# Two-layer network: state-space mixing, windowed and strided attention, feed-forward blocks

A Trainium2 kernel in Tile, and a series of changes to it. Each change is traced through the code, then its result is given.

The first layer turns a state-space recurrence into matrix products: `taps` and `build_m` form a local operator `mt` for chunks of four tokens, `inject` places chunk inputs in `sts`, `scan` carries the state over 64 chunks on VectorE, and `y_local` with `y_state` sum both parts in PSUM. A gated linear unit, two feed-forward blocks and one attention block follow, each fed mainly by `block`, which streams weight chunks by DMA, splits them into `hi` and `lo` parts on ScalarE and VectorE, and issues three matmuls per token half. In `s5_glu` the wrappers `T`, `A`, `G` and `W` keep the instructions issued through them in program order. Waits between engines come from the recorded reads and writes of each tile. The PSUM pools `ps_mm`, `ps_tr` and `ps_ms` hold four, two and two slots, which together are the eight banks.

## The inputs

The reference program's inputs, by name, type and shape:

~~~text
x: float32 [1, 256, 2048]
mix_norm: float32 [2, 2048]
ffn_norm: float32 [2, 2048]
ssm_a_re: float32 [1, 128, 64]
ssm_a_im: float32 [1, 128, 64]
ssm_log_dt: float32 [1, 128]
ssm_b_re: float32 [1, 128, 64, 16]
ssm_b_im: float32 [1, 128, 64, 16]
ssm_c_re: float32 [1, 128, 16, 64]
ssm_c_im: float32 [1, 128, 16, 64]
ssm_d: float32 [1, 2048]
w_glu: float32 [1, 2048, 4096]
kv_norm: float32 [2048]
w_kv: float32 [2048, 4096]
k_norm: float32 [128]
w_q: float32 [1, 2048, 6144]
q_norm: float32 [1, 3, 128]
w_o: float32 [1, 2048, 2048]
w_gate_up: float32 [2, 2048, 11264]
w_down: float32 [2, 5632, 2048]
~~~

## The kernel

This version passes the check below.

~~~python
import itertools
import math
from contextlib import ExitStack
import numpy as np
import concourse.bacc as bacc
import concourse.bass as bass
import concourse.tile as tile
from concourse import bass_utils, mybir
from concourse._compat import with_exitstack
FP32 = mybir.dt.float32
F32R = mybir.dt.float32r
I32 = mybir.dt.int32
AF = mybir.ActivationFunctionType
ALU = mybir.AluOpType
AX = mybir.AxisListType
PSUM = bass.MemoryType.PSUM
P = 128
D = 2048
SEQ = 256
KT = 16
DFF = 5632
NF = DFF // 512
NH = 16
HD = 128
NG = 3
GI = 16
NS = 64
EPS = 1e-6
SM_SCALE = float(HD) ** -0.5
BIG = 1e30
MAGIC = 12582912.0
LOG2E = 1.4426950408889634
LN2_HI = 0.693359375
LN2_LO = -2.12194440e-4
TWO_PI_1 = 6.28125
TWO_PI_2 = 0.0019350051879882812
TWO_PI_3 = 2.0 * math.pi - TWO_PI_1 - TWO_PI_2
SIN_C = [-1.66666666e-01, 8.33333133e-03, -1.98408945e-04, 2.75266386e-06, -2.39095852e-08]
COS_C = [-4.99999995e-01, 4.16666407e-02, -1.38884035e-03, 2.47618853e-05, -2.60770891e-07]
EXP_C = [1.0 / math.factorial(k) for k in range(8)]
NW = 14
LEAD = 16
class InOrder:
    def __init__(self, tc, engine):
        self.tc, self.engine = tc, engine
    def __getattr__(self, name):
        call = getattr(self.engine, name)
        return lambda *a, **k: self.tc.keep_in_program_order(call(*a, **k))
class Net:
    def __init__(self, ctx, tc, io):
        self.ctx, self.tc, self.nc, self.io = ctx, tc, tc.nc, io
        nc = self.nc
        self.const = ctx.enter_context(tc.tile_pool(name="const", bufs=1))
        self.xres = ctx.enter_context(tc.tile_pool(name="xres", bufs=2))
        self.act = ctx.enter_context(tc.tile_pool(name="act", bufs=6))
        self.ps_mm = ctx.enter_context(tc.tile_pool(name="ps_mm", bufs=4, space=PSUM))
        self.ps_tr = ctx.enter_context(tc.tile_pool(name="ps_tr", bufs=2, space=PSUM))
        self.ps_ms = ctx.enter_context(tc.tile_pool(name="ps_ms", bufs=2, space=PSUM))
        self.ident = self.const.tile([P, P], FP32, name="ident")
        self.mhalf = self.const.tile([P, 8], FP32, name="mhalf")
        nc.gpsimd.memset(self.mhalf, -0.5)
        self.now, self.todo = 0, {}
    def alloc_x(self):
        t = [self.xres.tile([P, 4, 512], FP32, name="xr", tag="xr") for _ in range(2)]
        self.x = [[t[th][:, nb] for nb in range(4)] for th in range(2)]
    def act_tile(self):
        return self.act.tile([P, 8, 2, SEQ], F32R, name="actt", tag="actt")
    def act_raw(self, shape):
        return self.act.tile(shape, FP32, name="actr", tag="actt")
    def open_weights(self):
        tc = self.tc
        self.wraw = self.ctx.enter_context(tc.tile_pool(name="wraw", bufs=3, side="right", reuse_waits="tile"))
        self.wsp = self.ctx.enter_context(tc.tile_pool(name="wsp", bufs=3, side="right", reuse_waits="tile"))
    def load_chunk(self, src):
        raw = self.wraw.tile([P, 4, 512], FP32, name="raw")
        self.nc.sync.dma_start(out=raw, in_=src)
        return raw
    def split(self, raw, half, scalar=None, vector=None):
        r = raw[:, 2 * half:2 * half + 2]
        hi = self.wsp.tile([P, 2, 512], F32R, name="whi")
        lo = self.wsp.tile([P, 2, 512], F32R, name="wlo")
        (scalar or self.nc.scalar).copy(out=hi, in_=r)
        (vector or self.nc.vector).tensor_tensor(out=lo, in0=r, in1=hi.bitcast(FP32), op=ALU.subtract)
        return [(hi[:, k], lo[:, k]) for k in range(2)]
    def warm(self, n, src, tensor):
        ps = self.ps_tr.tile([P, P], FP32, name="tr")
        for _ in range(n):
            tensor.matmul(ps, lhsT=src, rhs=src, start=True, stop=True)
    def open_block(self, n):
        return [[self.ps_mm.tile([P, 512], FP32, name="mm") for _ in range(2)], 0, n]
    def products(self, blk, ws, lhs, tensor=None):
        ps, k, n = blk
        matmul = (tensor or self.nc.tensor).matmul
        for hi, lo in ws:
            a = lhs[k]
            for th in range(2):
                ts = slice(th * P, (th + 1) * P)
                matmul(ps[th], lhsT=a[:, 0, ts], rhs=hi, start=(k == 0), stop=False)
                matmul(ps[th], lhsT=a[:, 0, ts], rhs=lo, start=False, stop=False)
                matmul(ps[th], lhsT=a[:, 1, ts], rhs=hi, start=False, stop=(k == n - 1))
            k += 1
        blk[1] = k
    def feed(self, blk, src, lhs):
        raw = self.load_chunk(src)
        for ws in [self.split(raw, half) for half in range(2)]:
            self.products(blk, ws, lhs)
            for f in self.todo.pop(self.now, ()):
                f()
            self.now += 1
    def defer(self, n, f):
        self.todo.setdefault(self.now + n, []).append(f)
    def flush(self):
        for t in sorted(self.todo):
            for f in self.todo.pop(t):
                f()
    def block(self, srcs, lhs):
        blk = self.open_block(4 * len(srcs))
        for src in srcs:
            self.feed(blk, src, lhs)
        return blk[0]
    def residual(self, nb, ps, dst=None):
        nc = self.nc
        for th in range(2):
            nc.vector.tensor_tensor(out=(self.x[th][nb] if dst is None else dst[th]),
                                    in0=self.x[th][nb], in1=ps[th], op=ALU.add)
    def stats_begin(self):
        self.ss = [self.const.tile([P, 4], FP32, name=f"ss{th}", tag=f"ss{th}", bufs=2) for th in range(2)]
    def stats(self, work, nb):
        nc = self.nc
        for th in range(2):
            junk = work.tile([P, 512], FP32, name="junk")
            nc.scalar.activation(out=junk, in_=self.x[th][nb], func=AF.Square,
                                 accum_out=self.ss[th][:, nb:nb + 1])
    def stats_end(self):
        nc = self.nc
        rs = []
        for th in range(2):
            m = self.const.tile([P, 1], FP32, name=f"m{th}", tag=f"m{th}", bufs=2)
            r = self.const.tile([P, 1], FP32, name=f"r{th}", tag=f"r{th}", bufs=2)
            nc.vector.tensor_reduce(out=m, in_=self.ss[th], axis=AX.X, op=ALU.add)
            nc.vector.tensor_scalar(out=m, in0=m, scalar1=1.0 / D, scalar2=EPS, op0=ALU.mult, op1=ALU.add)
            nc.gpsimd.tensor_tensor(out=r, in0=m, in1=self.mhalf[:, 0:1], op=ALU.pow)
            rs.append(r)
        return rs
    def xT_part(self, nb, sets):
        nc = self.nc
        for kp in range(2):
            ps = self.ps_tr.tile([P, 2, SEQ], FP32, name="tr")
            for k in range(2):
                for th in range(2):
                    c = (2 * kp + k) * P
                    nc.tensor.transpose(out=ps[:, k, th * P:(th + 1) * P], in_=self.x[th][nb][:, c:c + P],
                                        identity=self.ident)
            for k in range(2):
                kt = 4 * nb + 2 * kp + k
                for gains, lhs in sets:
                    a, g = lhs[kt], gains[:, kt:kt + 1]
                    nc.scalar.activation(out=a[:, 0], in_=ps[:, k], func=AF.Copy, scale=g)
                    nc.vector.scalar_tensor_tensor(out=a[:, 1], in0=ps[:, k], scalar=g,
                                                   in1=a[:, 0].bitcast(FP32), op0=ALU.mult, op1=ALU.subtract)
    def new_lhs(self):
        t = [self.act_tile() for _ in range(2)]
        return [t[k // 8][:, k % 8] for k in range(KT)]
    def gain_tile(self, name):
        t = self.const.tile([P, KT], FP32, name=name)
        self.nc.sync.dma_start(out=t, in_=self.io[name])
        return t
    def s5_glu(self):
        tc, nc, io = self.tc, self.nc, self.io
        late = tc.alloc_tile_pool(name="s5late", bufs=1)
        early = tc.alloc_tile_pool(name="s5early", bufs=1, side="right")
        V = nc.vector
        T, A, G, W = (InOrder(tc, e) for e in (nc.tensor, nc.scalar, nc.gpsimd, nc.vector))
        xc = self.act_raw([P, 32, 2, 4, GI])
        spp = early.tile([P, 3, 64], FP32, name="spp")
        nc.sync.dma_start(out=spp, in_=io["sp"])
        ds = late.tile([P, 2, 64], FP32, name="ds")
        dmask = late.tile([P, GI], FP32, name="dmask")
        nc.sync.dma_start(out=ds, in_=io["dsk"])
        nc.sync.dma_start(out=dmask, in_=io["dmask"])
        pairs = early.tile([P, P], FP32, name="pairs")
        nc.sync.dma_start(out=pairs, in_=io["pairs"])
        for q in range(2):
            nc.sync.dma_start(out=xc[:, 16 * q:16 * q + 16], in_=io["x_c"][:, 16 * q:16 * q + 16])
        bt = early.tile([P, 2, 64, GI], FP32, name="bt")
        gb = early.tile([P, 64, GI], FP32, name="gb")
        nc.sync.dma_start(out=gb, in_=io["gain_b"])
        for q in range(2):
            nc.sync.dma_start(out=bt[:, :, 32 * q:32 * q + 32], in_=io["b"][:, :, 32 * q:32 * q + 32])
        masks = late.tile([P, 2], FP32, name="masks")
        nc.sync.dma_start(out=masks, in_=io["masks"])
        nc.sync.dma_start(out=self.ident, in_=io["ident"])
        ct = self.xres.tile([P, 2, 64, GI], FP32, name="ct", tag="xr")
        nc.sync.dma_start(out=ct, in_=io["c"])
        def tl(nm, n=64, dt=FP32):
            return early.tile([P, n], dt, name=nm)
        def ts(out, i, s1, s2, o0, o1=None):
            if o1 is None:
                V.tensor_scalar(out=out, in0=i, scalar1=s1, scalar2=None, op0=o0)
            else:
                V.tensor_scalar(out=out, in0=i, scalar1=s1, scalar2=s2, op0=o0, op1=o1)
        def stt(out, i, s, j, o0, o1):
            V.scalar_tensor_tensor(out=out, in0=i, scalar=s, in1=j, op0=o0, op1=o1)
        def tt(out, i, j, o, eng=None):
            (eng or V).tensor_tensor(out=out, in0=i, in1=j, op=o)
        def exp(out, x, nm):
            t, n, e = tl(nm + "t"), tl(nm + "n"), tl(nm + "e", 64, I32)
            ts(x, x, -87.0, 88.0, ALU.max, ALU.min)
            ts(t, x, LOG2E, MAGIC, ALU.mult, ALU.add)
            ts(n, t, -MAGIC, None, ALU.add)
            stt(x, n, -LN2_HI, x, ALU.mult, ALU.add)
            stt(x, n, -LN2_LO, x, ALU.mult, ALU.add)
            ts(e, n, float(2 ** 23), float(127 * 2 ** 23), ALU.mult, ALU.add)
            ts(t, x, EXP_C[7], None, ALU.mult)
            for k in range(6, 0, -1):
                stt(t, t, EXP_C[k], x, ALU.add, ALU.mult)
            stt(out, t, 1.0, e.bitcast(FP32), ALU.add, ALU.mult)
        ub = [self.act_raw([P, 16, 2, 2, NS])]
        mt = self.act_raw([P, 4, 64, GI])
        sts = [self.act_raw([P, NS, 2, 32]) for _ in range(2)]
        ub.append(self.act_raw([P, 16, 2, 2, NS]))
        G.memset(mt[:, 0:3], 0.0)
        for st in sts:
            G.memset(st[:, 0], 0.0)
        dsm = late.tile([P, 64, GI], FP32, name="dsm")
        def d_skip():
            tt(ds[:, 0], ds[:, 0], ds[:, 1], ALU.mult, G)
            tt(dsm, ds[:, 0].unsqueeze(2).broadcast_to([P, 64, GI]),
               dmask.unsqueeze(1).broadcast_to([P, 64, GI]), ALU.mult, G)
        ssc = early.tile([P, 2, 4], FP32, name="ssc")
        for q in range(2):
            for s in range(4):
                junk = early.tile([P, 32, GI], FP32, name="xjunk", tag="gt", bufs=3)
                A.activation(out=junk, in_=xc[:, 16 * q:16 * q + 16, :, s].rearrange("p j x i -> p (j x) i"),
                             func=AF.Square, accum_out=ssc[:, q, s:s + 1])
        ps = self.ps_ms.tile([P, 4], FP32, name="ms")
        for q in range(2):
            T.matmul(ps, lhsT=pairs, rhs=ssc[:, q], start=(q == 0), stop=(q == 1))
        rc = early.tile([P, 4], FP32, name="rc")
        self.warm(NW, pairs, T)
        lr, dt, mag = tl("lr"), tl("dt"), tl("mag")
        li = spp[:, 1]
        ldt = tl("ldt")
        V.tensor_copy(out=ldt, in_=spp[:, 2])
        exp(dt, ldt, "e1")
        ang, q, sn, cs = tl("ang"), tl("q"), tl("sn"), tl("cs")
        tt(ang, li, dt, ALU.mult)
        ts(q, ang, 1.0 / (2.0 * math.pi), MAGIC, ALU.mult, ALU.add)
        ts(q, q, -MAGIC, None, ALU.add)
        stt(ang, q, -TWO_PI_1, ang, ALU.mult, ALU.add)
        stt(ang, q, -TWO_PI_2, ang, ALU.mult, ALU.add)
        stt(ang, q, -TWO_PI_3, ang, ALU.mult, ALU.add)
        ts(ang, ang, 0.5, None, ALU.mult)
        tt(q, ang, ang, ALU.mult)
        for dst, cc in ((sn, SIN_C), (cs, COS_C)):
            ts(dst, q, cc[4], None, ALU.mult)
            for k in range(3, -1, -1):
                stt(dst, dst, cc[k], q, ALU.add, ALU.mult)
        stt(sn, sn, 1.0, ang, ALU.add, ALU.mult)
        ts(cs, cs, 1.0, None, ALU.add)
        xr = tl("xr")
        ts(lr, spp[:, 0], -1e-4, None, ALU.min)
        tt(xr, lr, dt, ALU.mult)
        exp(mag, xr, "e2")
        lam = early.tile([P, 2, 64], FP32, name="lam")
        t1, t2 = tl("t1"), tl("t2")
        stt(t1, sn, 2.0, cs, ALU.mult, ALU.mult)
        tt(lam[:, 1], t1, mag, ALU.mult)
        stt(t2, sn, -2.0, sn, ALU.mult, ALU.mult)
        stt(lam[:, 0], t2, 1.0, mag, ALU.add, ALU.mult)
        def form(nm, z):
            f = late.tile([P, 2, 2, 64], FP32, name=nm)
            W.tensor_copy(out=f[:, 0, 0], in_=z[:, 0])
            W.tensor_copy(out=f[:, 1, 1], in_=z[:, 0])
            W.tensor_copy(out=f[:, 1, 0], in_=z[:, 1])
            W.tensor_scalar(out=f[:, 0, 1], in0=z[:, 1], scalar1=-1.0, scalar2=None, op0=ALU.mult)
            return f
        def cmul(out, f, z):
            pr = early.tile([P, 2, 2, 64], FP32, name="pr")
            tt(pr, f, z.unsqueeze(1).broadcast_to([P, 2, 2, 64]), ALU.mult, W)
            tt(out, pr[:, :, 0], pr[:, :, 1], ALU.add, W)
        pf = [form("pf1", lam)]
        W.tensor_scalar(out=rc, in0=ps, scalar1=1.0 / D, scalar2=EPS, op0=ALU.mult, op1=ALU.add)
        G.tensor_tensor(out=rc, in0=rc, in1=self.mhalf[:, 0:4], op=ALU.pow)
        pw = [lam]
        def power():
            k = len(pf) + 1
            z = early.tile([P, 2, 64], FP32, name=f"pw{k}")
            cmul(z, pf[0], pw[-1])
            pw.append(z)
            pf.append(form(f"pf{k}", z))
        gps = [early.tile([P, 2, 16, 4, GI], FP32, name=f"gp{qr}") for qr in range(4)]
        gpa = [self.ps_mm.tile([P, 16, GI], FP32, name="mm") for _ in range(2)]
        gpb = [early.tile([P, 16, GI], FP32, name=f"gpb{k}") for k in range(2)]
        tb2 = self.ps_mm.tile([P, 2, 2, 64], FP32, name="mm")
        tb = self.ps_mm.tile([P, 2, 2, 2, 64], FP32, name="mm")
        tabs = [tb[:, 0], tb[:, 1], tb2]
        def gain(qr):
            mo = 16 * qr
            tt(gps[qr][:, :, :, 3], bt[:, :, mo:mo + 16],
               gb[:, mo:mo + 16].unsqueeze(1).broadcast_to([P, 2, 16, GI]), ALU.mult, W)
        def scale_x(h):
            for s in range(4):
                v = xc[:, 16 * h:16 * h + 16, :, s].rearrange("p j x i -> p (j x) i")
                A.activation(out=v, in_=v, func=AF.Copy, scale=rc[:, s:s + 1])
        def build_u(h):
            for q4 in range(4):
                ps = (self.ps_tr.tile([P, 4, 2, NS], FP32, name="tr") if q4 < 2 else
                      self.ps_ms.tile([P, 4, 2, NS], FP32, name="ms"))
                for j in range(4):
                    for y in range(2):
                        src = xc[64 * h:64 * h + 64, 2 * (4 * q4 + j) + y].rearrange("p x s i -> p (x s i)")
                        T.transpose(out=ps[:, j, y], in_=src,
                                    identity=self.ident[64 * h:64 * h + 64, 64 * h:64 * h + 64])
                for xx in range(2):
                    A.activation(out=ub[h][:, 4 * q4:4 * q4 + 4, :, xx], in_=ps, func=AF.Copy,
                                 scale=masks[:, xx:xx + 1])
        def taps(qr):
            mo = 16 * qr
            g = gps[qr]
            for s in range(2, -1, -1):
                for r, pr in enumerate((gpa, gpb)):
                    for k in range(2):
                        tt(pr[k], tabs[2 - s][:, k, r, mo:mo + 16].unsqueeze(2).broadcast_to([P, 16, GI]),
                           g[:, r, :, 3], ALU.mult, W)
                for k in range(2):
                    tt(g[:, k, :, s], gpa[k], gpb[k], ALU.add, W)
        def taps_T(i):
            g, j2 = gps[i // 4], i % 4
            gtt = early.tile([P, 2, 2, P], FP32, name="gt", tag="gt", bufs=3)
            ps = self.ps_tr.tile([P, 2, 2, P], FP32, name="tr")
            for j in range(2):
                for ri in range(2):
                    T.transpose(out=ps[:, j, ri],
                                in_=g[:, ri, 4 * j2 + 2 * j:4 * j2 + 2 * j + 2].rearrange("p x s i -> p (x s i)"),
                                identity=self.ident)
            A.copy(out=gtt, in_=ps)
            return gtt
        def inject(i, gtt):
            qr, j2 = divmod(i, 4)
            st, mo = sts[qr // 2], 16 * (qr % 2)
            ps = self.ps_ms.tile([P, 2, 2, 2, NS], FP32, name="ms")
            for j in range(2):
                ju = (qr % 2) * 8 + 2 * j2 + j
                for ri in range(2):
                    for y in range(2):
                        T.matmul(ps[64 * y:64 * y + 64, j, ri],
                                 lhsT=gtt[:, j, ri, 64 * y:64 * y + 64],
                                 rhs=ub[qr // 2][:, ju, y].rearrange("p x c -> p (x c)"),
                                 start=True, stop=True)
            for j in range(2):
                m0 = mo + 4 * j2 + 2 * j
                A.copy(out=st[:, 1:64, :, m0:m0 + 2].rearrange("p c r m -> p r m c"),
                       in_=ps[:, j, :, :, 0:63])
        cp = late.tile([P, 2, 64, GI], FP32, name="cp")
        cf = late.tile([P, 2, 2, 64], FP32, name="cform")
        def coefs():
            den, nr = tl("den"), tl("nr")
            ni = lam[:, 1]
            yield lambda: tt(t1, lr, lr, ALU.mult, W)
            yield lambda: tt(t2, li, li, ALU.mult, W)
            yield lambda: W.tensor_scalar(out=nr, in0=lam[:, 0], scalar1=-1.0, scalar2=None, op0=ALU.add)
            yield lambda: tt(den, t1, t2, ALU.add, W)
            yield lambda: tt(t1, nr, lr, ALU.mult, W)
            yield lambda: tt(t2, ni, li, ALU.mult, W)
            yield lambda: W.reciprocal(out=den, in_=den)
            yield lambda: tt(t1, t1, t2, ALU.add, W)
            yield lambda: tt(t2, nr, li, ALU.mult, W)
            yield lambda: tt(cf[:, 0, 0], t1, den, ALU.mult, W)
            yield lambda: tt(t1, ni, lr, ALU.mult, W)
            yield lambda: W.tensor_scalar(out=cf[:, 1, 1], in0=cf[:, 0, 0], scalar1=-1.0, scalar2=None,
                                          op0=ALU.mult)
            yield lambda: tt(t1, t2, t1, ALU.subtract, W)
            yield lambda: tt(cf[:, 0, 1], t1, den, ALU.mult, W)
            yield lambda: W.tensor_copy(out=cf[:, 1, 0], in_=cf[:, 0, 1])
        def pair(out, f, src):
            pr = late.tile([P, 2, 16, GI], FP32, name="fpr", bufs=2)
            tt(pr, f.unsqueeze(3).broadcast_to([P, 2, 16, GI]), src, ALU.mult, G)
            tt(out, pr[:, 0], pr[:, 1], ALU.add, G)
        def build_c(qr):
            mo = 16 * qr
            for k in range(2):
                pair(cp[:, k, mo:mo + 16], cf[:, k, :, mo:mo + 16], ct[:, :, mo:mo + 16])
        def m_operand(qr, j4):
            m0 = 16 * qr + 8 * j4
            cb = early.tile([P, 2, 4, 2, 32], FP32, name="cb", tag="cb", bufs=2)
            src = cp[:, :, m0:m0 + 8].rearrange("p r (j x) o -> p r j (x o)", x=2)
            for y in range(2):
                A.activation(out=cb[:, :, :, y], in_=src, func=AF.Copy, scale=masks[:, y:y + 1])
            return cb
        def build_m(qr):
            cbs = [m_operand(qr, j4) for j4 in range(2)]
            ps = self.ps_ms.tile([P, 8, 2, 2, GI], FP32, name="ms")
            for j in range(8):
                for ri in range(2):
                    T.matmul(ps[:, j], lhsT=gps[qr][:, ri, 2 * j:2 * j + 2].rearrange("p x s i -> p (x s i)"),
                             rhs=cbs[j // 4][:, ri, j % 4].rearrange("p y c -> p (y c)"),
                             start=(ri == 0), stop=(ri == 1))
            return ps
        def store_m(qr, ps):
            mo = 16 * qr
            for xx in range(2):
                r = slice(64 * xx, 64 * xx + 64)
                tt(mt[r, 3, mo:mo + 16].rearrange("p (j y) o -> p j y o", y=2), ps[r, :, :, xx],
                   dsm[r, mo:mo + 16].rearrange("p (j y) o -> p j y o", y=2), ALU.add, W)
            for t in range(3):
                n = 16 * (t + 1)
                for xx in range(2):
                    nc.sync.dma_start(out=mt[64 * xx:64 * xx + n, t, mo:mo + 16],
                                      in_=mt[64 * xx + 64 - n:64 * xx + 64, 3, mo:mo + 16])
        def scan(h):
            st = sts[h]
            f, pr = tb[:, 0, h], tb[:, 1, h]
            f = f.rearrange("p k (r m) -> p k r m", r=2)
            pr = pr.rearrange("p k (r m) -> p k r m", r=2)
            for c in range(63):
                hh, v = st[:, c], st[:, c + 1]
                yield lambda: tt(pr, f, hh.unsqueeze(1).broadcast_to([P, 2, 2, 32]), ALU.mult, W)
                yield lambda: tt(v, v, pr[:, :, 0], ALU.add, W)
                yield lambda: tt(v, v, pr[:, :, 1], ALU.add, W)
        def run(*its):
            its = list(its)
            while its:
                for it in list(its):
                    op = next(it, None)
                    if op is None:
                        its.remove(it)
                    else:
                        op()
        def steps(n, *its):
            run(*[itertools.islice(it, 3 * n) for it in its])
        fds = {}
        def powers(qr):
            mo = 16 * qr
            for t in range(4):
                for k in range(2):
                    pair(fds[qr][:, t, k], pf[t][:, :, k, mo:mo + 16], cp[:, :, mo:mo + 16])
        def y_local(qr, pool, nm):
            pss = [pool.tile([P, 8, 4, GI], FP32, name=nm) for _ in range(2)]
            for jq in range(8):
                for y in range(2):
                    for xx in range(2):
                        T.matmul(pss[y][64 * xx:64 * xx + 64, jq],
                                 lhsT=ub[qr // 2][:, (qr % 2) * 8 + jq, y, xx],
                                 rhs=mt[:, :, 2 * (8 * qr + jq) + y],
                                 start=(jq == 0), stop=False, skip_group_check=True)
            return pss
        def y_state(qr, pss):
            st, mo = sts[qr // 2], 16 * (qr % 2)
            for jq in range(8):
                for ri in range(2):
                    for xx in range(2):
                        for y in range(2):
                            r = slice(64 * y, 64 * y + 64)
                            T.matmul(pss[y][64 * xx:64 * xx + 64, jq],
                                     lhsT=st[r, 0:64, ri, mo + 2 * jq + xx],
                                     rhs=fds[qr][r, :, ri, 2 * jq + xx],
                                     start=False, stop=(ri == 1), skip_group_check=True)
        def gelu(pss):
            gm = late.tile([P, 2, 4, 4, 2, GI], FP32, name="gm", tag="gm", bufs=2)
            for j4 in range(2):
                for y in range(2):
                    A.activation(out=gm[:, j4, :, :, y].rearrange("p t j o -> p j t o"),
                                 in_=pss[y][:, 4 * j4:4 * j4 + 4], func=AF.Gelu_apprx_tanh)
            return gm
        def y_T(qr, gm):
            for j4 in range(2):
                pt = self.ps_tr.tile([P, 4, 2, NS], FP32, name="tr")
                for t in range(4):
                    T.transpose(out=pt[:, t], in_=gm[:, j4, t].rearrange("p j y o -> p (j y o)"),
                                identity=self.ident)
                for xx in range(2):
                    a = lhs[4 * qr + 2 * j4 + xx]
                    hi = a[:, 0].rearrange("p (c t) -> p t c", t=4)
                    lo = a[:, 1].rearrange("p (c t) -> p t c", t=4)
                    A.copy(out=hi, in_=pt[:, :, xx])
                    tt(lo, pt[:, :, xx], hi.bitcast(FP32), ALU.subtract, W)
        power()
        gain(0)
        gain(1)
        power()
        gain(2)
        gain(3)
        power()
        run(coefs())
        for k in range(3):
            W.tensor_copy(out=tabs[k], in_=pf[k])
        for h in range(2):
            scale_x(h)
        for qr in range(4):
            build_c(qr)
        d_skip()
        fds = {qr: self.xres.tile([P, 4, 2, 16, GI], FP32, name="fdx", tag="xr") for qr in range(2)}
        for qr in range(2):
            powers(qr)
        build_u(0)
        taps(0)
        gtt = taps_T(0)
        for i in range(16):
            if i % 4 == 3 and i < 15:
                taps(i // 4 + 1)
            g0, gtt = gtt, taps_T(i + 1) if i < 15 else None
            inject(i, g0)
            if i == 6:
                build_u(1)
        fd = self.act_raw([P, 2, 4, 2, 16, GI])
        for qr in (2, 3):
            fds[qr] = fd[:, qr - 2]
            powers(qr)
        for h in range(2):
            W.tensor_copy(out=tb[:, 0, h].rearrange("p k (r m) -> p k r m", r=2),
                          in_=pf[3][:, :, :, 32 * h:32 * h + 32])
        sa, sb = scan(0), scan(1)
        steps(LEAD, sa)
        ms = {qr: build_m(qr) for qr in range(2)}
        for k, qr in enumerate(range(4)):
            steps((14, 5, 10, 5)[k], sa, sb)
            store_m(qr, ms[qr])
            if qr < 2:
                ms[qr + 2] = build_m(qr + 2)
        warm = late.tile([P, 1], FP32, name="warm")
        A.activation(out=warm, in_=masks[:, 0:1], func=AF.Gelu_apprx_tanh)
        early.release()
        self.open_weights()
        yl = {0: y_local(0, self.ps_ms, "ms"), 1: y_local(1, self.ps_tr, "tr")}
        steps(63 - LEAD - 34, sa, sb)
        ws = {}
        def prepare(c):
            raw = self.load_chunk(io["w_glu"][4, c])
            ws[c] = [self.split(raw, half, A, W) for half in range(2)]
        gtile = {}
        def channels(qr):
            if qr % 2 == 0:
                gtile[qr // 2] = self.act_tile()
                lhs.extend(gtile[qr // 2][:, k] for k in range(8))
            y_T(qr, gms[qr])
        lhs = []
        steps(4, sb)
        prepare(0)
        for qr in range(2):
            y_state(qr, yl[qr])
        gms = {qr: gelu(yl[qr]) for qr in range(2)}
        steps(8, sb)
        channels(0)
        gb0 = self.open_block(KT)
        for w in ws.pop(0):
            self.products(gb0, w, lhs, T)
        yl[2] = y_local(2, self.ps_ms, "ms")
        run(sb)
        prepare(1)
        channels(1)
        for w in ws.pop(1):
            self.products(gb0, w, lhs, T)
        y_state(2, yl[2])
        gms[2] = gelu(yl[2])
        yl[3] = y_local(3, self.ps_mm, "mm")
        y_state(3, yl[3])
        prepare(2)
        channels(2)
        gms[3] = gelu(yl[3])
        for w in ws.pop(2):
            self.products(gb0, w, lhs, T)
        prepare(3)
        channels(3)
        for w in ws.pop(3):
            self.products(gb0, w, lhs, T)
        late.release()
        with tc.tile_pool(name="glu", bufs=2, reuse_waits="tile") as work:
            gains = {n: self.gain_tile(n) for n in ("g_ffn0", "g_mix1", "g_kv", "g_ffn1")}
            self.alloc_x()
            for th in range(2):
                for nb in range(4):
                    nc.sync.dma_start(out=self.x[th][nb], in_=io["x_t"][th][:, nb * 512:(nb + 1) * 512])
            self.stats_begin()
            for nb in range(4):
                ps = gb0[0] if nb == 0 else self.block([io["w_glu"][4 + nb, c] for c in range(4)], lhs)
                sg = []
                for th in range(2):
                    s = work.tile([P, 512], FP32, name="sg", bufs=4)
                    nc.scalar.activation(out=s, in_=ps[th], func=AF.Sigmoid)
                    sg.append(s)
                ps = self.block([io["w_glu"][nb, c] for c in range(4)], lhs)
                for th in range(2):
                    nc.vector.tensor_tensor(out=sg[th], in0=ps[th], in1=sg[th], op=ALU.mult)
                    nc.vector.tensor_tensor(out=self.x[th][nb], in0=self.x[th][nb], in1=sg[th], op=ALU.add)
                self.stats(work, nb)
                if nb == 0:
                    nxt = [(gains["g_ffn0"], self.new_lhs())]
                self.xT_part(nb, nxt)
            return [l for _, l in nxt], self.stats_end(), gains
    def ffn(self, layer, lhs, rs, nxt=None, out=None):
        nc, io = self.nc, self.io
        with self.tc.tile_pool(name=f"ffn{layer}", bufs=2, reuse_waits="tile") as work:
            rr = None
            for phase, fbs in enumerate((range(0, 6), range(6, NF))):
                hts = {}
                for f in fbs:
                    sg, hh = [], []
                    ps = self.block([io["w_gu"][layer, f, c] for c in range(4)], lhs)
                    for th in range(2):
                        s = work.tile([P, 512], FP32, name="sg", bufs=4)
                        nc.scalar.activation(out=s, in_=ps[th], func=AF.Silu, scale=rs[th])
                        sg.append(s)
                    ps = self.block([io["w_gu"][layer, NF + f, c] for c in range(4)], lhs)
                    for th in range(2):
                        nc.vector.scalar_tensor_tensor(out=sg[th], in0=ps[th], scalar=rs[th], in1=sg[th],
                                                       op0=ALU.mult, op1=ALU.mult)
                    i = f - fbs[0]
                    if i % 2 == 0:
                        ht = self.act_tile()
                    for kp in range(2):
                        pt = self.ps_tr.tile([P, 2, SEQ], FP32, name="tr")
                        for k in range(2):
                            for th in range(2):
                                c = (2 * kp + k) * P
                                nc.tensor.transpose(out=pt[:, k, th * P:(th + 1) * P], in_=sg[th][:, c:c + P],
                                                    identity=self.ident)
                        k0 = 4 * (i % 2) + 2 * kp
                        nc.scalar.copy(out=ht[:, k0:k0 + 2, 0], in_=pt)
                        nc.vector.tensor_tensor(out=ht[:, k0:k0 + 2, 1], in0=pt,
                                                in1=ht[:, k0:k0 + 2, 0].bitcast(FP32), op=ALU.subtract)
                    for k in range(4):
                        hts[4 * i + k] = ht[:, 4 * (i % 2) + k]
                last = phase == 1
                if last and out is None:
                    self.stats_begin()
                    nxt = [(g, self.new_lhs()) for g in nxt]
                for nb in range(4):
                    ps = self.block([io["w_down"][layer, nb, f] for f in fbs], hts)
                    if last and out is not None:
                        for th in range(2):
                            o = work.tile([P, 512], FP32, name="o")
                            nc.vector.tensor_tensor(out=o, in0=self.x[th][nb], in1=ps[th], op=ALU.add)
                            nc.scalar.dma_start(out=out[th][:, nb * 512:(nb + 1) * 512], in_=o)
                    else:
                        self.residual(nb, ps)
                    if last and out is None:
                        self.stats(work, nb)
                        self.xT_part(nb, nxt)
            if out is None:
                return [l for _, l in nxt], self.stats_end()
    def attention(self, kvl, ql, rs, gain):
        nc, io, tc = self.nc, self.io, self.tc
        work = tc.alloc_tile_pool(name="attn", bufs=2, reuse_waits="tile")
        dm0 = work.tile([P, NG, P], FP32, name="dm0", bufs=1)
        dm1 = work.tile([P, NG, SEQ], FP32, name="dm1", bufs=1)
        hg = work.tile([P, 4], FP32, name="hg", bufs=1)
        nc.sync.dma_start(out=dm0, in_=io["dist0"])
        nc.sync.dma_start(out=dm1, in_=io["dist1"])
        nc.sync.dma_start(out=hg, in_=io["headg"])
        r2 = []
        for th in range(2):
            t = work.tile([P, 1], FP32, name=f"r2{th}", bufs=1)
            nc.vector.tensor_scalar(out=t, in0=rs[th], scalar1=rs[th], scalar2=1.0 / HD, op0=ALU.mult, op1=ALU.mult)
            r2.append(t)
        def head_norm(ps):
            ssq = work.tile([P, 2, 4], FP32, name="ssq")
            sc = work.tile([P, 2, 4], FP32, name="sc")
            ns = []
            for th in range(2):
                sq = work.tile([P, 4, HD], FP32, name="sq", bufs=1)
                nc.scalar.activation(out=sq, in_=ps[th].rearrange("p (h e) -> p h e", h=4), func=AF.Square)
                nc.vector.tensor_reduce(out=ssq[:, th], in_=sq, axis=AX.X, op=ALU.add)
                nc.vector.tensor_scalar(out=ssq[:, th], in0=ssq[:, th], scalar1=r2[th], scalar2=EPS,
                                        op0=ALU.mult, op1=ALU.add)
            nc.gpsimd.tensor_tensor(out=sc, in0=ssq, in1=self.mhalf.rearrange("p (a b) -> p a b", a=2), op=ALU.pow)
            for th in range(2):
                nc.vector.tensor_scalar(out=sc[:, th], in0=sc[:, th], scalar1=rs[th], scalar2=None, op0=ALU.mult)
                qs = work.tile([P, 4, HD], FP32, name="qs", bufs=2)
                nc.vector.tensor_tensor(out=qs, in0=ps[th].rearrange("p (h e) -> p h e", h=4),
                                        in1=sc[:, th].unsqueeze(2).broadcast_to([P, 4, HD]), op=ALU.mult)
                ns.append(qs)
            return ns
        def heads_T(ns, hp):
            pt = self.ps_tr.tile([P, 2, SEQ], FP32, name="tr")
            for hh in range(2):
                for th in range(2):
                    nc.tensor.transpose(out=pt[:, hh, th * P:(th + 1) * P], in_=ns[th][:, 2 * hp + hh],
                                        identity=self.ident)
            return pt
        kT = self.act_raw([P, NH, SEQ])
        vv = self.act_raw([P, 2, D])
        def k_T(ns, nb, hp):
            pt = heads_T(ns, hp)
            h = 4 * nb + 2 * hp
            nc.scalar.activation(out=kT[:, h:h + 2], in_=pt, func=AF.Copy, scale=hg[:, 3:4])
        for nb in range(4):
            ps = self.block([io["w_kv"][nb, c] for c in range(4)], kvl)
            ns = head_norm(ps)
            for hp in range(2):
                self.defer(2 + hp, lambda ns=ns, nb=nb, hp=hp: k_T(ns, nb, hp))
        for nb in range(4):
            ps = self.block([io["w_kv"][4 + nb, c] for c in range(4)], kvl)
            for th in range(2):
                nc.scalar.activation(out=vv[:, th, nb * 512:(nb + 1) * 512], in_=ps[th], func=AF.Copy,
                                     scale=rs[th])
        oT = self.new_lhs()
        qT, pps, pTs = {}, {}, {}
        def q_T(ns, b, hp):
            pt = heads_T(ns, hp)
            if hp == 0:
                qT[b] = work.tile([P, 4, SEQ], FP32, name="qT", bufs=4)
            for k in range(2):
                u = 2 * hp + k
                g = (4 * b + u) % NG
                nc.scalar.activation(out=qT[b][:, u], in_=pt[:, k], func=AF.Copy, scale=hg[:, g:g + 1])
        def scores(h, th):
            us = [NG * h + g for g in range(NG)]
            q = [qT[u // 4][:, u % 4] for u in us]
            cs = [-(2.0 ** (-8.0 * (u + 1) / (NG * NH))) / SM_SCALE for u in us]
            n = P * (th + 1)
            sc = work.tile([P, NG, n], FP32, name=f"s{th}", bufs=1)
            dm = dm0 if th == 0 else dm1
            if th == 0:
                pa = self.ps_tr.tile([P, NG, P], FP32, name="tr")
                pss = [pa[:, g] for g in range(NG)]
            else:
                pa = self.ps_ms.tile([P, 2, SEQ], FP32, name="ms")
                pb = self.ps_ms.tile([P, SEQ], FP32, name="ms")
                pss = [pa[:, 0], pa[:, 1], pb]
            for g in range(NG):
                nc.tensor.matmul(pss[g], lhsT=q[g][:, th * P:(th + 1) * P], rhs=kT[:, h, 0:n],
                                 start=True, stop=True)
            for g in range(NG):
                nc.vector.scalar_tensor_tensor(out=sc[:, g], in0=dm[:, g], scalar=cs[g], in1=pss[g],
                                               op0=ALU.mult, op1=ALU.add)
            mx = work.tile([P, 1], FP32, name="mx")
            nc.vector.tensor_reduce(out=mx, in_=sc.rearrange("p g n -> p (g n)"), axis=AX.X, op=ALU.max)
            nc.vector.tensor_scalar(out=mx, in0=mx, scalar1=-SM_SCALE, scalar2=None, op0=ALU.mult)
            z = work.tile([P, 1], FP32, name="z")
            nc.scalar.activation(out=sc, in_=sc, func=AF.Exp, scale=SM_SCALE, bias=mx, accum_out=z)
            nc.vector.reciprocal(out=z, in_=z)
            pr = work.tile([P, n], FP32, name=f"p{th}", bufs=2)
            nc.scalar.activation(out=pr, in_=sc[:, 0], func=AF.Copy, scale=z)
            for g in range(1, NG):
                nc.vector.scalar_tensor_tensor(out=pr, in0=sc[:, g], scalar=z, in1=pr,
                                               op0=ALU.mult, op1=ALU.add)
            pps[h, th] = pr
        def p_T(h):
            pp = [pps.pop((h, th)) for th in range(2)]
            pt = self.ps_tr.tile([P, 3, P], FP32, name="tr")
            nc.tensor.transpose(out=pt[:, 0], in_=pp[0], identity=self.ident)
            nc.tensor.transpose(out=pt[:, 1], in_=pp[1][:, 0:P], identity=self.ident)
            nc.tensor.transpose(out=pt[:, 2], in_=pp[1][:, P:SEQ], identity=self.ident)
            pTs[h] = work.tile([P, 3, P], FP32, name="pT", bufs=1)
            nc.scalar.copy(out=pTs[h], in_=pt)
        def values(h):
            pT = pTs.pop(h)
            po = self.ps_ms.tile([P, SEQ], FP32, name="ms")
            nc.tensor.matmul(po, lhsT=vv[:, 0, h * HD:(h + 1) * HD], rhs=pT[:, 0:2].rearrange("p a b -> p (a b)"),
                             start=True, stop=False)
            nc.tensor.matmul(po[:, P:SEQ], lhsT=vv[:, 1, h * HD:(h + 1) * HD], rhs=pT[:, 2],
                             start=False, stop=True)
            a = oT[h]
            nc.scalar.copy(out=a[:, 0], in_=po)
            nc.vector.tensor_tensor(out=a[:, 1], in0=po, in1=a[:, 0].bitcast(FP32), op=ALU.subtract)
        NQ = NG * 4
        QD, HD0, SP, S1, PT, PV = (2, 1), (5, 3), (4, 3), 1, 5, 7
        free = self.now
        for b in range(NQ):
            ps = self.block([io["w_q"][b, c] for c in range(4)], ql)
            ns = head_norm(ps)
            end = b == NQ - 1
            for hp in range(2):
                self.defer(QD[end] + hp, lambda ns=ns, b=b, hp=hp: q_T(ns, b, hp))
            for h in range((4 * b) // NG, (4 * b + 4) // NG):
                at = max(free, self.now + HD0[end])
                free = at + (SP[1] if b >= NQ - 2 else SP[0])
                for d, f in ((0, lambda h: scores(h, 0)), (S1, lambda h: scores(h, 1)), (PT, p_T), (PV, values)):
                    self.defer(at + d - self.now, lambda f=f, h=h: f(h))
        blks = [self.open_block(NH) for _ in range(2)]
        for c in range(3):
            for nb in range(2):
                self.feed(blks[nb], io["w_o"][nb, c], oT)
        self.flush()
        self.stats_begin()
        nxt = (gain, self.new_lhs())
        for nb in range(4):
            if nb < 2:
                self.feed(blks[nb], io["w_o"][nb, 3], oT)
                ps = blks[nb][0]
            else:
                ps = self.block([io["w_o"][nb, c] for c in range(4)], oT)
            self.residual(nb, ps)
            for th in range(2):
                junk = work.tile([P, 512], FP32, name="sq", tag="sq", bufs=1)
                nc.scalar.activation(out=junk, in_=self.x[th][nb], func=AF.Square,
                                     accum_out=self.ss[th][:, nb:nb + 1])
            self.xT_part(nb, [nxt])
        rs = self.stats_end()
        work.release()
        return nxt[1], rs
@with_exitstack
def yoco_kernel(ctx: ExitStack, tc: tile.TileContext, io: dict):
    net = Net(ctx, tc, io)
    (l0,), rs, gains = net.s5_glu()
    (kvl, ql), rs = net.ffn(0, l0, rs, nxt=[gains["g_kv"], gains["g_mix1"]])
    l1, rs = net.attention(kvl, ql, rs, gains["g_ffn1"])
    net.ffn(1, l1, rs, out=io["out"])
def _chunks(w):
    k, n = w.shape
    return np.ascontiguousarray(w.reshape(k // 512, 4, P, n // 512, 512).transpose(3, 0, 2, 1, 4))
def _layouts(x, mix_norm, ffn_norm, ssm_a_re, ssm_a_im, ssm_log_dt, ssm_b_re, ssm_b_im, ssm_c_re, ssm_c_im,
             ssm_d, w_glu, kv_norm, w_kv, k_norm, w_q, q_norm, w_o, w_gate_up, w_down):
    f = np.float32
    ca = np.ascontiguousarray
    def gmaj(a):
        r = a.reshape((32, 2, 2) + a.shape[1:])
        return r
    def pstate(a):
        return gmaj(a).transpose(1, 3, 0, 2).reshape(P, 64)
    ldt = np.broadcast_to(ssm_log_dt[0][:, None], (128, NS))
    sp = np.stack([pstate(ssm_a_re[0]), pstate(ssm_a_im[0]), pstate(ldt)], axis=1)
    def pb(a):
        return gmaj(a).transpose(1, 3, 0, 2, 4).reshape(P, 64, GI)
    b = np.stack([pb(ssm_b_re[0]), pb(ssm_b_im[0])], axis=1)
    cT = [ssm_c_re[0].transpose(0, 2, 1), ssm_c_im[0].transpose(0, 2, 1)]
    c = np.stack([pb(t) for t in cT], axis=1)
    pairs = np.tile(np.eye(NS, dtype=f), (2, 2))
    gm = mix_norm[0].reshape(32, 2, 2, GI)
    gain_b = np.broadcast_to(gm.transpose(1, 0, 2, 3)[:, None], (2, NS, 32, 2, GI)).reshape(P, 64, GI)
    def xrow(a):
        r = a.reshape(32, 2, 2, GI).transpose(2, 3, 0, 1).reshape(2, 1, GI, 64)
        return np.broadcast_to(r, (2, 4, GI, 64)).reshape(P, 64)
    dsk = np.stack([xrow(ssm_d[0]), xrow(mix_norm[0])], axis=1)
    dmask = np.zeros((2, 4, GI, GI), f)
    dmask[:, 3] = np.eye(GI, dtype=f)
    dmask = dmask.reshape(P, GI)
    rows = np.arange(P)
    masks = np.stack([rows < 64, rows >= 64], axis=1).astype(f)
    x2 = x.reshape(SEQ, D)
    wg = w_glu[0].reshape(8, 4, 2, 2, GI, 2 * D).transpose(0, 3, 1, 2, 4, 5).reshape(D, 2 * D)
    t = np.arange(SEQ)[:, None]
    s = np.arange(SEQ)[None, :]
    dd = t - s
    oks = [(dd >= 0) & (dd <= 128), (dd >= 0) & (dd % 4 == 0), (dd >= 0) & (dd % 16 == 0)]
    dist = np.stack([np.where(o, dd, BIG) for o in oks], axis=1).astype(f)
    def gv(v):
        return ca(v.reshape(KT, P).T)
    return {
        "ident": np.eye(P, dtype=f),
        "sp": sp, "b": b, "c": c, "pairs": pairs, "gain_b": gain_b, "dsk": dsk, "dmask": dmask, "masks": masks,
        "x_c": x2.reshape(NS, 4, 2, 32, 32).reshape(NS, 4, 2, 32, 2, GI).transpose(2, 0, 3, 4, 1, 5).reshape(P, 32, 2, 4, GI), "x_t": x2.reshape(2, P, D),
        "g_ffn0": gv(ffn_norm[0]), "g_ffn1": gv(ffn_norm[1]), "g_mix1": gv(mix_norm[1]), "g_kv": gv(kv_norm),
        "headg": np.concatenate([q_norm[0], k_norm[None]], axis=0).T,
        "dist0": dist[:P, :, :P], "dist1": dist[P:],
        "w_glu": _chunks(wg), "w_kv": _chunks(w_kv), "w_q": _chunks(w_q[0].reshape(D, NG, NH, HD).transpose(0, 2, 1, 3).reshape(D, NG * NH * HD)), "w_o": _chunks(w_o[0]),
        "w_gu": np.stack([_chunks(w_gate_up[i]) for i in range(2)]),
        "w_down": np.stack([_chunks(w_down[i]) for i in range(2)]),
    }
def kernel(**inputs):
    arrays = {k: np.ascontiguousarray(v) for k, v in _layouts(**{k: np.asarray(v) for k, v in inputs.items()}).items()}
    nc = bacc.Bacc("TRN2", target_bir_lowering=False, num_devices=1)
    io = {k: nc.dram_tensor(k, v.shape, FP32, kind="ExternalInput").ap() for k, v in arrays.items()}
    out = nc.dram_tensor("out", (2, P, D), FP32, kind="ExternalOutput")
    io["out"] = out.ap()
    with tile.TileContext(nc) as tc:
        yoco_kernel(tc, io)
    res = bass_utils.run_bass_kernel_spmd(nc, [arrays], core_ids=[0])
    return res.results[0]["out"].reshape(1, SEQ, D)
~~~

## The check

Each version is built for the chip and then run in the instruction-level simulator with its race detector on. The run must end, and the outputs must be finite and agree with the reference within bounds. A version can fail by a data race (a PSUM bank conflict among them), a semaphore race, a deadlock, NaN or inf, wrong values, a read of memory that it has not written, or a refusal by the build. The simulator fills memory that was never written with NaN and refuses most reads of bytes that still belong to an earlier tile. Tile gives a tile its slot at its first write; tiles of one tag take their slots in the order in which the code first writes them, while other ready work may be reordered; a deadlock over slots is found when the kernel is built.

## Change 1, to the kernel above

~~~diff
--- before.py
+++ after.py
@@ -39,7 +39,7 @@
 COS_C = [-4.99999995e-01, 4.16666407e-02, -1.38884035e-03, 2.47618853e-05, -2.60770891e-07]
 EXP_C = [1.0 / math.factorial(k) for k in range(8)]
 NW = 14
-LEAD = 16
+LEAD = 20
 class InOrder:
     def __init__(self, tc, engine):
         self.tc, self.engine = tc, engine
~~~

The change raises `LEAD` from 16 to 20, so `sa` runs four more scan steps alone and the later shared call `steps(63 - LEAD - 34, sa, sb)` runs nine steps instead of thirteen. Two things are to be checked: whether `sa` completes all 63 steps of `sts[0]` before `y_state(0)` reads it, and whether `sb` completes all 63 steps of `sts[1]` before `y_state(2)` reads it.

`scan(h)` yields three operations for each of its 63 values of `c`, and `steps(n, ...)` draws `3 * n` of them through `islice`, which takes none beyond its count. `sa` is drawn for 20 steps by `steps(LEAD, sa)`, for 14, 5, 10 and 5 in the `store_m` loop, and for `63 - 20 - 34 = 9` in the shared call. The sum is 63, so the last step writes `st[:, 63]`. These calls all stand above `y_state(qr, yl[qr])`, whose matmuls read `st[r, 0:64, ...]` and wait for the recorded VectorE writes.

`sb` gets 34 steps in the loop and 9 in the shared call, which makes 43. `steps(4, sb)` and `steps(8, sb)` bring it to 55. `run(sb)` carries no count, so it drains the remaining 24 operations, which are 8 steps, above `y_state(2, yl[2])`.

`run(sb)` also stands above `y_local(3, self.ps_mm, "mm")`, so the last use of `tb` still precedes that request for `ps_mm` slots. Both states are complete when they are read.

Verdict: it passes the check.

Result: the version passed the check.

## Change 2, to the kernel above

~~~diff
--- before.py
+++ after.py
@@ -321,10 +321,10 @@
             for s in range(2, -1, -1):
                 for r, pr in enumerate((gpa, gpb)):
                     for k in range(2):
-                        tt(pr[k], tabs[2 - s][:, k, r, mo:mo + 16].unsqueeze(2).broadcast_to([P, 16, GI]),
-                           g[:, r, :, 3], ALU.mult, W)
+                        yield lambda: tt(pr[k], tabs[2 - s][:, k, r, mo:mo + 16].unsqueeze(2)
+                                         .broadcast_to([P, 16, GI]), g[:, r, :, 3], ALU.mult, W)
                 for k in range(2):
-                    tt(g[:, k, :, s], gpa[k], gpb[k], ALU.add, W)
+                    yield lambda: tt(g[:, k, :, s], gpa[k], gpb[k], ALU.add, W)
         def taps_T(i):
             g, j2 = gps[i // 4], i % 4
             gtt = early.tile([P, 2, 2, P], FP32, name="gt", tag="gt", bufs=3)
~~~

The change puts `yield lambda:` before each multiply and add in `taps`, so the function becomes a generator of operations. Two things are to be checked: whether each yielded operation runs while `pr`, `k`, `r` and `s` hold the values meant for it, and whether every call of `taps` drives the generator, so that slots 0 to 2 of `gps[qr]` are written before `taps_T` and `build_m` read them.

The lambdas close over `pr`, `k`, `r` and `s` of the generator's frame, and those names move only when the generator is advanced. `run` calls `op()` directly after `next(it, None)`, before the next advance. Under `run`, each operation would therefore see the values meant for it.

`taps` is called in two places: `taps(0)` before the loop and `taps(i // 4 + 1)` inside it. Both are bare statements, and neither passes its result to `run` or `steps`. Calling a function that contains `yield` only creates a generator object; its body does not start. Every such object is dropped, so no multiply or add is issued. `gain` writes only `gps[qr][:, :, :, 3]`, and slots 0 to 2 are written nowhere else.

`taps_T(0)` is the next reader. It transposes `g[:, ri, ...]` flattened as `(x s i)`, 128 columns of which 96 have `s` below 3 and were never written. The simulator holds NaN there. The transposes put it in 96 of the 128 partitions of `ps`, the `"tr"` tile that `A.copy(out=gtt, in_=ps)` reads.

Verdict: it produces NaN or inf.

Result: the version produced NaN or inf.

~~~text
NonfiniteError: tr_420 has 49152 nan elements, 75%
~~~

## Change 3, to the kernel above

~~~diff
--- before.py
+++ after.py
@@ -401,8 +401,7 @@
             mo = 16 * qr
             for xx in range(2):
                 r = slice(64 * xx, 64 * xx + 64)
-                tt(mt[r, 3, mo:mo + 16].rearrange("p (j y) o -> p j y o", y=2), ps[r, :, :, xx],
-                   dsm[r, mo:mo + 16].rearrange("p (j y) o -> p j y o", y=2), ALU.add, W)
+                A.copy(out=mt[r, 3, mo:mo + 16].rearrange("p (j y) o -> p j y o", y=2), in_=ps[r, :, :, xx])
             for t in range(3):
                 n = 16 * (t + 1)
                 for xx in range(2):
~~~

The change makes `store_m` fill `mt[r, 3]` with a ScalarE copy of `ps` in place of a VectorE add of `ps` and `dsm`. Two things are to be checked: whether the skip term held in `dsm` still reaches the output that `y_local` computes from `mt`, and whether the copy on `A` is ordered after the matmuls of `build_m` and before the DMAs that read `mt[:, 3]`.

`d_skip` multiplies `ssm_d` in `ds[:, 0]` by the mixing gain in `ds[:, 1]` and spreads the product over `dmask` into `dsm`. `dmask` is an identity at `s = 3` and zero elsewhere, so `dsm` is the lag-zero skip term. Its only reader was the add in `store_m`. After the change `dsm` is written and never read, and `mt[r, 3]` holds just the product of `gps` and `cbs` from `build_m`, which contains no `ssm_d`. The three DMAs per half copy the last 16, 32 and 48 rows of `mt[:, 3]` into slots 0, 1 and 2, so the diagonal is missing for all four tokens of a chunk. `y_local` multiplies `ub` by this `mt`; `y_state` adds only state terms.

The copy reads the `ps` that `build_m` filled, so it waits for those matmuls, and the DMAs read the `mt[:, 3]` it writes, so they wait for it. The order holds.

The loss is therefore in the arithmetic. `gelu` is applied to a sum without the skip input, and every later block builds on it, so the output disagrees with the reference.

Verdict: it gives wrong values.

Result: the version gave wrong values.

~~~text
output 0 (1, 256, 2048): relative error 1.345e+00 (under 2e-2 is asked for); farthest at (0, 143, 423): 33.268524169921875 for -41.47848892211914
~~~

## Change 4, to the kernel above

~~~diff
--- before.py
+++ after.py
@@ -290,8 +290,7 @@
             pw.append(z)
             pf.append(form(f"pf{k}", z))
         gps = [early.tile([P, 2, 16, 4, GI], FP32, name=f"gp{qr}") for qr in range(4)]
-        gpa = [self.ps_mm.tile([P, 16, GI], FP32, name="mm") for _ in range(2)]
-        gpb = [early.tile([P, 16, GI], FP32, name=f"gpb{k}") for k in range(2)]
+        gpr = [self.ps_mm.tile([P, 2, 16, GI], FP32, name="mm") for _ in range(2)]
         tb2 = self.ps_mm.tile([P, 2, 2, 64], FP32, name="mm")
         tb = self.ps_mm.tile([P, 2, 2, 2, 64], FP32, name="mm")
         tabs = [tb[:, 0], tb[:, 1], tb2]
@@ -319,12 +318,11 @@
             mo = 16 * qr
             g = gps[qr]
             for s in range(2, -1, -1):
-                for r, pr in enumerate((gpa, gpb)):
-                    for k in range(2):
-                        tt(pr[k], tabs[2 - s][:, k, r, mo:mo + 16].unsqueeze(2).broadcast_to([P, 16, GI]),
-                           g[:, r, :, 3], ALU.mult, W)
                 for k in range(2):
-                    tt(g[:, k, :, s], gpa[k], gpb[k], ALU.add, W)
+                    tt(gpr[k], tabs[2 - s][:, k, :, mo:mo + 16].unsqueeze(3).broadcast_to([P, 2, 16, GI]),
+                       g[:, :, :, 3], ALU.mult, W)
+                for k in range(2):
+                    tt(g[:, k, :, s], gpr[k][:, 0], gpr[k][:, 1], ALU.add, W)
         def taps_T(i):
             g, j2 = gps[i // 4], i % 4
             gtt = early.tile([P, 2, 2, P], FP32, name="gt", tag="gt", bufs=3)
~~~

The change replaces the `gpa` and `gpb` tiles with two wider `gpr` tiles from `ps_mm`, and `taps` forms both products of a `k` in one multiply and then adds the two halves. Two things are to be checked: whether VectorE can read both inputs of that add from where `gpr[k]` lies, and whether the two `gpr` tiles, `tb2` and `tb` fit the banks and four slots of `ps_mm`.

`gpr` is allocated from `self.ps_mm`, a pool opened with `space=PSUM`. The first instructions of `taps(0)` are the two multiplies for `s = 2`. Each reads `tabs[0]`, a view of `tb` in PSUM, and `g[:, :, :, 3]` in SBUF, and writes fp32 to `gpr[k]`. That is one PSUM input and a legal PSUM output.

The next instruction is `tt(g[:, k, :, s], gpr[k][:, 0], gpr[k][:, 1], ALU.add, W)` with `k = 0`. Its `in0` and `in1` are two halves of one `ps_mm` tile, so both tensor inputs lie in PSUM. The Trainium skill's page on PSUM allows a VectorE instruction at most one tensor input from there, and says that trn2 reads the second as zeros without an error. This is thus a limit of the chip, which would lose half of each sum. The build refuses the add.

The space does fit. A `gpr` tile holds `2 * 16 * 16` fp32 values, 2048 bytes or one bank; `tb` also takes 2048 and `tb2` 1024. Four tiles meet four slots of one bank each.

Verdict: the build refuses it.

Result: the version was refused by the build.

~~~text
AssertionError: tensor_tensor: in0 and in1 cannot both be in PSUM; an instruction reads at most one non-scalar input from PSUM (copy one to SBUF first)
  line 495, in s5_glu: taps(0)
  line 325, in taps: tt(g[:, k, :, s], gpr[k][:, 0], gpr[k][:, 1], ALU.add, W)
  line 205, in tt: (eng or V).tensor_tensor(out=out, in0=i, in1=j, op=o)
  line 48, in <lambda>: return lambda *a, **k: self.tc.keep_in_program_order(call(*a, **k))
~~~
